# Weight-sum staging for the feed-forward blocks loaded straight from DRAM, with the scalar and vector engine order inside a block rearranged

A Trainium2 kernel in raw Bass, reviewed for correctness before it was run.

## The reference

~~~python
import jax, jax.numpy as jnp
from jax import lax
import numpy as np
D_MODEL = 1024
BATCH = 1
SEQ = 512
DEPTH = 2
DEC_BATCH = 8
DEC_SEQ = 1
PAST_LEN = 2048
PAGE_SIZE = 128
N_MIXERS = 2
N_HEADS = 8
QK_NOPE_DIM = 128
QK_ROPE_DIM = 64
QK_HEAD_DIM = QK_NOPE_DIM + QK_ROPE_DIM
V_HEAD_DIM = 128
Q_LORA_RANK = D_MODEL // 2
KV_LORA_RANK = D_MODEL // 4
ROPE_THETA = 10000.0
CONV_WIDTH = 3
D_FF = 2816
EPS = 1e-6
Q_BLOCK = 128
ATTN_SCALE = QK_HEAD_DIM ** -0.5
kernel_name = "hybrid_mla_shortconv_macaron_step"
def rmsnorm(x, g):
    xf = x.astype(jnp.float32)
    inv = lax.rsqrt(jnp.mean(xf * xf, axis=-1, keepdims=True) + EPS)
    return (xf * inv).astype(x.dtype) * g
def rope(x, pos):
    half = QK_ROPE_DIM // 2
    inv_freq = ROPE_THETA ** (-jnp.arange(half, dtype=jnp.float32) / half)
    ang = pos.astype(jnp.float32)[:, None] * inv_freq[None, :]
    shape = (ang.shape[0],) + (1,) * (x.ndim - 3) + (half,)
    cos = jnp.cos(ang).reshape(shape)
    sin = jnp.sin(ang).reshape(shape)
    x1 = x[..., :half].astype(jnp.float32)
    x2 = x[..., half:].astype(jnp.float32)
    return jnp.concatenate([x1 * cos - x2 * sin, x1 * sin + x2 * cos], axis=-1).astype(x.dtype)
def swiglu(h, wg, wu, wd):
    return (jax.nn.silu(h @ wg) * (h @ wu)) @ wd
def mla_project(h, pos, w_dq, q_a_norm, w_uq, w_dkv, kv_a_norm, q_norm):
    cq = rmsnorm(h @ w_dq, q_a_norm)
    q = jnp.einsum('btr,rhd->bthd', cq, w_uq)
    q = jnp.concatenate([q[..., :QK_NOPE_DIM], rope(q[..., QK_NOPE_DIM:], pos)], axis=-1)
    q = rmsnorm(q, q_norm)
    kv = h @ w_dkv
    lat = rmsnorm(kv[..., :KV_LORA_RANK], kv_a_norm)
    kr = rope(kv[..., KV_LORA_RANK:], pos)
    return q, lat, kr
def mla_keys(lat, kr, w_uk, k_norm):
    k_nope = jnp.einsum('...c,chd->...hd', lat, w_uk)
    k_rope = jnp.broadcast_to(kr[..., None, :], k_nope.shape[:-1] + (QK_ROPE_DIM,))
    return rmsnorm(jnp.concatenate([k_nope, k_rope], axis=-1), k_norm)
def mla_prompt(h, w_dq, q_a_norm, w_uq, w_dkv, kv_a_norm, q_norm, k_norm, w_uk, w_uv, w_o):
    b, s, _ = h.shape
    pos = jnp.arange(s, dtype=jnp.int32)
    q, lat, kr = mla_project(h, pos, w_dq, q_a_norm, w_uq, w_dkv, kv_a_norm, q_norm)
    k = mla_keys(lat, kr, w_uk, k_norm)
    v = jnp.einsum('bsc,chd->bshd', lat, w_uv)
    nb = s // Q_BLOCK
    kpos = jnp.arange(s, dtype=jnp.int32)
    def attend_block(args):
        qb, blk = args
        sc = jnp.einsum('bqhd,bkhd->bhqk', qb, k).astype(jnp.float32) * ATTN_SCALE
        qpos = blk * Q_BLOCK + jnp.arange(Q_BLOCK, dtype=jnp.int32)
        sc = jnp.where(kpos[None, :] <= qpos[:, None], sc, -jnp.inf)
        p = jax.nn.softmax(sc, axis=-1).astype(v.dtype)
        return jnp.einsum('bhqk,bkhd->bqhd', p, v)
    qblocks = q.reshape(b, nb, Q_BLOCK, N_HEADS, QK_HEAD_DIM).transpose(1, 0, 2, 3, 4)
    o = lax.map(attend_block, (qblocks, jnp.arange(nb, dtype=jnp.int32)))
    o = o.transpose(1, 0, 2, 3, 4).reshape(b, s, N_HEADS, V_HEAD_DIM)
    return jnp.einsum('bshv,hvd->bsd', o, w_o), lat, kr
def mla_sample(h, cache_latent, cache_krope, page_table,
               w_dq, q_a_norm, w_uq, w_dkv, kv_a_norm, q_norm, k_norm, w_uk, w_uv, w_o):
    ds = h.shape[1]
    pos = PAST_LEN + jnp.arange(ds, dtype=jnp.int32)
    q, lat_new, kr_new = mla_project(h, pos, w_dq, q_a_norm, w_uq, w_dkv, kv_a_norm, q_norm)
    kpos = jnp.arange(PAST_LEN + ds, dtype=jnp.int32)
    qpos = PAST_LEN + jnp.arange(ds, dtype=jnp.int32)
    mask = kpos[None, :] <= qpos[:, None]
    def one_seq(args):
        qs, pages, ln, kn = args
        lat_all = jnp.concatenate([cache_latent[pages].reshape(PAST_LEN, KV_LORA_RANK), ln], axis=0)
        kr_all = jnp.concatenate([cache_krope[pages].reshape(PAST_LEN, QK_ROPE_DIM), kn], axis=0)
        k = mla_keys(lat_all, kr_all, w_uk, k_norm)
        sc = jnp.einsum('qhd,khd->hqk', qs, k).astype(jnp.float32) * ATTN_SCALE
        sc = jnp.where(mask[None], sc, -jnp.inf)
        p = jax.nn.softmax(sc, axis=-1).astype(lat_all.dtype)
        o_lat = jnp.einsum('hqk,kc->qhc', p, lat_all)
        return jnp.einsum('qhc,chd->qhd', o_lat, w_uv)
    o = lax.map(one_seq, (q, page_table, lat_new, kr_new))
    return jnp.einsum('bshv,hvd->bsd', o, w_o), lat_new, kr_new
def short_conv(h, buf, w_conv_in, conv_w, w_conv_out):
    t = h.shape[1]
    bcx = h @ w_conv_in
    gb = bcx[..., :D_MODEL]
    gc = bcx[..., D_MODEL:2 * D_MODEL]
    xv = bcx[..., 2 * D_MODEL:]
    u = gc * xv
    u_ext = jnp.concatenate([buf, u], axis=1)
    y = sum(conv_w[j] * u_ext[:, j:j + t] for j in range(CONV_WIDTH))
    return (gb * y) @ w_conv_out, u_ext[:, -(CONV_WIDTH - 1):]
def setup_inputs(seed: int = 0) -> dict:
    key = jax.random.key(seed)
    ks = iter(jax.random.split(key, 40))
    f32 = jnp.float32
    def w(shape, fan_in):
        return jax.random.normal(next(ks), shape, f32) * (fan_in ** -0.5)
    def gain(shape):
        return 1.0 + 0.05 * jax.random.normal(next(ks), shape, f32)
    n_pages = PAST_LEN // PAGE_SIZE
    n_used = DEC_BATCH * n_pages
    n_pool = (n_used * 5) // 4
    x_prompt = jax.random.normal(next(ks), (BATCH, SEQ, D_MODEL), f32)
    x_sample = jax.random.normal(next(ks), (DEC_BATCH, DEC_SEQ, D_MODEL), f32)
    cache_latent = jax.random.normal(next(ks), (n_pool, PAGE_SIZE, KV_LORA_RANK), f32)
    cache_krope = jax.random.normal(next(ks), (n_pool, PAGE_SIZE, QK_ROPE_DIM), f32)
    state_conv = jax.random.normal(next(ks), (DEC_BATCH, CONV_WIDTH - 1, D_MODEL), f32)
    page_table = jax.random.permutation(next(ks), n_pool)[:n_used].reshape(DEC_BATCH, n_pages).astype(jnp.int32)
    return {
        "x_prompt": x_prompt, "x_sample": x_sample,
        "cache_latent": cache_latent, "cache_krope": cache_krope, "state_conv": state_conv,
        "page_table": page_table,
        "norm_ffn1": gain((DEPTH, D_MODEL)),
        "w_ffn1_gate": w((DEPTH, D_MODEL, D_FF), D_MODEL),
        "w_ffn1_up": w((DEPTH, D_MODEL, D_FF), D_MODEL),
        "w_ffn1_down": w((DEPTH, D_FF, D_MODEL), D_FF),
        "norm_mix": gain((DEPTH, D_MODEL)),
        "norm_ffn2": gain((DEPTH, D_MODEL)),
        "w_ffn2_gate": w((DEPTH, D_MODEL, D_FF), D_MODEL),
        "w_ffn2_up": w((DEPTH, D_MODEL, D_FF), D_MODEL),
        "w_ffn2_down": w((DEPTH, D_FF, D_MODEL), D_FF),
        "w_dq": w((D_MODEL, Q_LORA_RANK), D_MODEL),
        "q_a_norm": gain((Q_LORA_RANK,)),
        "w_uq": w((Q_LORA_RANK, N_HEADS, QK_HEAD_DIM), Q_LORA_RANK),
        "w_dkv": w((D_MODEL, KV_LORA_RANK + QK_ROPE_DIM), D_MODEL),
        "kv_a_norm": gain((KV_LORA_RANK,)),
        "q_norm": gain((QK_HEAD_DIM,)),
        "k_norm": gain((QK_HEAD_DIM,)),
        "w_uk": w((KV_LORA_RANK, N_HEADS, QK_NOPE_DIM), KV_LORA_RANK),
        "w_uv": w((KV_LORA_RANK, N_HEADS, V_HEAD_DIM), KV_LORA_RANK),
        "w_o_attn": w((N_HEADS, V_HEAD_DIM, D_MODEL), N_HEADS * V_HEAD_DIM),
        "w_conv_in": w((D_MODEL, 3 * D_MODEL), D_MODEL),
        "conv_w": w((CONV_WIDTH, D_MODEL), CONV_WIDTH),
        "w_conv_out": w((D_MODEL, D_MODEL), D_MODEL),
    }
def reference(x_prompt, x_sample, cache_latent, cache_krope, state_conv, page_table,
              norm_ffn1, w_ffn1_gate, w_ffn1_up, w_ffn1_down, norm_mix, norm_ffn2,
              w_ffn2_gate, w_ffn2_up, w_ffn2_down,
              w_dq, q_a_norm, w_uq, w_dkv, kv_a_norm, q_norm, k_norm, w_uk, w_uv, w_o_attn,
              w_conv_in, conv_w, w_conv_out):
    xp, xs = x_prompt, x_sample
    mla_w = (w_dq, q_a_norm, w_uq, w_dkv, kv_a_norm, q_norm, k_norm, w_uk, w_uv, w_o_attn)
    for i in range(DEPTH):
        xp = xp + 0.5 * swiglu(rmsnorm(xp, norm_ffn1[i]), w_ffn1_gate[i], w_ffn1_up[i], w_ffn1_down[i])
        xs = xs + 0.5 * swiglu(rmsnorm(xs, norm_ffn1[i]), w_ffn1_gate[i], w_ffn1_up[i], w_ffn1_down[i])
        hp = rmsnorm(xp, norm_mix[i])
        hs = rmsnorm(xs, norm_mix[i])
        if i % N_MIXERS == 0:
            mp, lat_p, kr_p = mla_prompt(hp, *mla_w)
            ms, lat_s, kr_s = mla_sample(hs, cache_latent, cache_krope, page_table, *mla_w)
        else:
            zero_buf = jnp.zeros((hp.shape[0], CONV_WIDTH - 1, D_MODEL), hp.dtype)
            mp, conv_p = short_conv(hp, zero_buf, w_conv_in, conv_w, w_conv_out)
            ms, conv_s = short_conv(hs, state_conv, w_conv_in, conv_w, w_conv_out)
        xp = xp + mp
        xs = xs + ms
        xp = xp + 0.5 * swiglu(rmsnorm(xp, norm_ffn2[i]), w_ffn2_gate[i], w_ffn2_up[i], w_ffn2_down[i])
        xs = xs + 0.5 * swiglu(rmsnorm(xs, norm_ffn2[i]), w_ffn2_gate[i], w_ffn2_up[i], w_ffn2_down[i])
    return (xp, xs, lat_p, kr_p, conv_p, lat_s, kr_s, conv_s)
_drawn_inputs = setup_inputs
def setup_inputs(seed=0):
    import zlib
    import numpy as np
    out = dict(_drawn_inputs(seed))
    spreads = {}
    factors = {'q_a_norm': 5.504, 'q_norm': 5.68, 'k_norm': 5.401}
    for name, (base, spread) in spreads.items():
        noise = np.random.default_rng([zlib.crc32(name.encode()), seed]).standard_normal(out[name].shape)
        drawn = base * np.exp(spread * noise) if base else spread * noise
        out[name] = __import__('jax').numpy.asarray(drawn.astype(out[name].dtype))
    for name, factor in factors.items():
        out[name] = (out[name] * factor).astype(out[name].dtype)
    return out
~~~

## The kernel before

This version passed the check below.

Parts that the change does not touch are left out, as marked.

~~~python
from contextlib import ExitStack
import numpy as np
import concourse.bass as bass
from concourse import mybir
F32 = mybir.dt.float32
F32R = mybir.dt.float32r
I32 = mybir.dt.int32
ALU = mybir.AluOpType
ACT = mybir.ActivationFunctionType
AX = mybir.AxisListType
P = 128
D = 1024
KD = D // P
SEQ = 512
QT = SEQ // P
DEC = 8
T = SEQ + DEC
HALF = T // 2
FF = 2816
NF = FF // P
H = 8
NOPE = 128
ROPE = 64
RH = ROPE // 2
HD = NOPE + ROPE
VD = 128
QR = 512
KQ = QR // P
CL = 256
KC = CL // P
PAST = 2048
PAGE = 128
PAGES = PAST // PAGE
POOL = 160
EPS = 1e-6
ATTN_SCALE = HD ** -0.5
THETA = 10000.0
NEG = -1e30
CONV = 3
RAW = 4
UC = 1024
PAIRS = (4, 4, 3)
BASES = (0, 8, 16)
BLOCKS = 38
LOADS = 66
PARTS = 248
ADDS = 4
KH = KD // 2
W = UC // 2
EA, EB, OA, OB, M0, M2, M1, M3 = range(8)
MIX = 8 * HALF
SET = 7 * HALF
NT = QT + 1
ROW = CL + 2 + ROPE
ONE = CL
KR = CL + 2
QUAD = 32
GROUPS = P // QUAD
XHALF = D // 2
XG, XS = 0, 72
def col0(i):
    return DEC + P * i if i < QT else 0
def width(i):
    return P if i < QT else DEC
def cols(t, start, n):
# ... lines 66 to 68 left out
class Unit:
    in_parts = ()
    blocks_after = ()
    def __init__(self, base, it=0, step=0):
        assert step % RAW == 0
        self.raw = base + LOADS * sum(1 for q in Unit.blocks_after if q <= base)
        self.slot, self.half = self.raw % RAW, base % 2
        self.n = base + step * it
        self.turns = turns(self.raw) + (step // RAW) * it
        self.at = self.raw + step * it
class Chain:
    def __init__(self, eng, sem):
# ... lines 81 to 85 left out
def build(nc, a, out, stages=("ffn0", "mla", "ffn1", "ffn2", "conv", "ffn3")):
    ctx = ExitStack()
    with ctx:
        def sb(name, shape, dt=F32, scope=ctx):
            return scope.enter_context(nc.sbuf_tensor(name, shape, dt))
        def sem(name):
            return ctx.enter_context(nc.semaphore(name))
        ps = ctx.enter_context(nc.psum_tensor("ps", [P, 8, 512], F32))
        xT = sb("xT", [P, KD * T])
        raw = sb("raw", [P, RAW, UC])
        w_hi = sb("w_hi", [P, 2, UC], F32R)
        w_lo = sb("w_lo", [P, 2, UC], F32R)
# ... lines 98 to 120 left out
        with ExitStack() as z:
            z.enter_context(nc.sbuf_tensor("pair1_space", [P, 2 * SET], F32))
            scaled1 = sb("scaled1", [P, 2, MIX], F32, z)
        with ExitStack() as z:
# ... lines 125 to 128 left out
            z.enter_context(nc.sbuf_tensor("sqb_space", [P, 8 * T], F32))
            k_nat = sb("k_nat", [P, QT, H * NOPE], F32, z)
        ctx.enter_context(nc.sbuf_tensor("h_space", [P, 2 * KD * T], F32))
        with ExitStack() as m:
# ... lines 133 to 138 left out
            with ExitStack() as r:
                last2_hi = sb("last2_hi", [P, 6 * T], F32R, r)
                last2_lo = sb("last2_lo", [P, 6 * T], F32R, r)
                r.enter_context(nc.sbuf_tensor("before_state", [P, 4 * SET - 12 * T], F32))
                st_nat = sb("st_nat", [2 * DEC, D], F32, r)
            with ExitStack() as r:
                r.enter_context(nc.sbuf_tensor("pair2_space", [P, 2 * SET], F32))
# ... lines 146 to 155 left out
            m.enter_context(nc.sbuf_tensor("h2_space", [P, 2 * KD * T], F32))
            hs = sb("hs", [P, KH, 2, SET], F32R, m)
            wsum63 = sb("wsum63", [P, 2 * W], F32, m)
            wsum75 = sb("wsum75", [P, 2 * W], F32, m)
# ... lines 160 to 173 left out
        with ExitStack() as m:
# ... lines 175 to 181 left out
            m.enter_context(nc.sbuf_tensor("q_space", [P, 3 * H // 2 * T], F32))
# ... lines 183 to 223 left out
            m.enter_context(nc.sbuf_tensor("k_space", [P, (3 * H // 2 + 8) * SEQ], F32))
# ... lines 225 to 239 left out
            m.enter_context(nc.sbuf_tensor("late_space", [P, 6 * T * 2 + KC * H * NOPE], F32))
# ... lines 241 to 252 left out
            nb = sb("nb", [P, QT * H], F32, m)
            sums = sb("sums", [P, QT * H], F32, m)
            rs = sb("rs", [P, QT * H], F32, m)
            kr_newT = sb("kr_newT", [ROPE, DEC], F32, m)
# ... lines 257 to 263 left out
        first_added, tile_added = sem("first_added"), sem("tile_added")
        sums_in, sums_added = sem("sums_in"), sem("sums_added")
        x_in, small_in, consts_made = [sem("x_in0"), sem("x_in1")], sem("small_in"), sem("consts_made")
        xt_made, gains_made, small_T, xs_made = sem("xt_made"), sem("gains_made"), sem("small_T"), sem("xs_made")
        GAINS_T, STATE_T, TAIL_T = 1, 2, 3
        more_in, h_dec_made = sem("more_in"), sem("h_dec_made")
        XS_COPIED, XS_ROUNDED = 1, 2
# ... lines 271 to 279 left out
        WUK_IN, WUV_IN = 16, 32
        SUMS_COPIED, KR_NEW_COPIED = 1, 2
# ... lines 282 to 322 left out
        CONSTS_MADE, STATE_COPIED = 1, 2
# ... lines 324 to 329 left out
        ALL = ("ffn0", "mla", "ffn1", "ffn2", "conv", "ffn3")
        GAIN = [ALL.index(s) for s in stages]
        FFN_NORM = [stages.index(f"ffn{i}") if f"ffn{i}" in stages else None for i in range(4)]
        MLA_NORM, CONV_NORM = (stages.index(s) if s in stages else None for s in ("mla", "conv"))
        ROW_USE = {}
        CQ, KV, UQ, UK, UV, WO = 0, 4, 8, 14, 16, 18
        plan, u = [], 0
        NU = {"ffn": 2, "mla": 26, "conv": 4 * KD}
# ... lines 338 to 342 left out
        LAST_UNIT = u
        Unit.blocks_after = tuple(u0 + 2 for s, u0 in plan if s[:3] == "ffn")
        Unit.in_parts = tuple(Unit(u0 + UQ + j).raw for s, u0 in plan if s == "mla" for j in range(6))
        def slot0_free(n):
            return KD * n + 5
        def slot(s):
            return ps[:, 2 * s:2 * s + 2, 0:HALF]
        def two(ap):
            return ap.rearrange("p (b n) -> p b n", b=2)
        halves = raw[:].rearrange("p r (h c) -> p (r h) c", h=2)
        ffns = [(s, u0) for s, u0 in plan if s[:3] == "ffn"]
        FFN_AT = {int(s[-1]): k for k, (s, _) in enumerate(ffns)}
        FFNS_BEFORE = lambda n: len([s for s in stages[:n] if s[:3] == "ffn"])
        ORDER = ([("T", 0, 0), ("C", 0, 1), ("C", 0, 2)] + [("S", 0, y) for y in range(3, 8)] + [("S", 1, 0)]
                 + [("D", 0, y) for y in range(4)] + [("S", 1, y) for y in range(1, 8)] + [("S", 2, 0)]
                 + [("D", 1, y) for y in range(4)] + [("S", 2, y) for y in range(1, 6)] + [("P", 2, y) for y in range(8)])
        SIZE = {"T": 0, "C": 6, "S": 8, "D": 8, "P": 2}
        size_of = lambda z: SIZE[z[0]] + (2 if z[0] == "P" and z[2] < 2 else 0)
        GATE, UP = 0, 2
        M12, M63, M75, M4 = 0, 2, 4, 6
        RING = 6
        C1_B, C1_D, C1_MADE, C2_MADE = range(1, ADDS + 1)
        TILES, PAIRS_ALL, LAST = NF, sum(PAIRS), 6
        BLOCKS_S = sum(1 for z in ORDER if z[0] in "SD")
        PLAIN0 = 3 + BLOCKS_S
        class Block:
            def __init__(self, at, b):
                self.at, self.b, self.idx = at, b, PLAIN0 * at + b
                self.kind, self.c, y = ORDER[b]
                self.stage, self.u0 = stages.index(ffns[at][0]), ffns[at][1]
                self.after_mla = self.stage - 1 == MLA_NORM
                self.out, self.gated, self.plain = self.kind == "D", self.kind in "TCS", self.kind == "P"
                self.width = UC // 2
                if self.out:
                    self.d, self.o = y, KD * at + KD // 2 * self.c + y
                elif self.plain:
                    self.j = y
                else:
# ... lines 381 to 383 left out
                    self.f = BASES[2] + y if self.c == 2 else BASES[self.c] + y // 2 + y % 2 * PAIRS[self.c]
                    self.last = self.c == 2
                self.local = sum(size_of(z) for z in ORDER[:b])
                self.p = PARTS * at + self.local
# ... lines 388 to 391 left out
                self.slots = (self.bank // 2, self.bank // 2 + 1)
                self.raw = Unit(self.u0).raw + min(2 * b, PLAIN0 + b)
                self.loads = 1 if self.plain else 2
            def end(self, q, n=1):
                return self.p + q + n
            def raw_slot(self, j):
                return (self.raw + j) % RAW
            def raw_row(self, j):
                return raw[:, self.raw_slot(j), 0:2 * self.width]
            def raw_half(self, j, h):
                return raw[:, self.raw_slot(j), h * self.width:(h + 1) * self.width]
            def side(self):
                return slice(2 * self.odd * HALF, 2 * (self.odd + 1) * HALF)
# ... lines 405 to 407 left out
            def third(self):
                return acc[:, self.b % 2 * HALF:(self.b % 2 + 1) * HALF]
            def sums(self):
                return (wsum75b, wsum75)[self.b % 2]
            def second(self):
                x = OB if self.odd else EB
                return mixes[:, x * HALF:(x + 1) * HALF]
            def loaded(self, eng, j):
                eng.wait_ge(weights_in[self.raw_slot(j)], 16 * turns(self.raw + j))
            def slot_free(self, act, q, n=2):
                last = self.local + q + n
                if last <= 2:
                    if self.at:
                        act.wait_ge(part_used, self.p - self.local)
                elif last <= 4:
                    act.wait_ge(unit_used, self.u0 + 1)
                elif self.b == 3 and q == M75:
# ... lines 425 to 433 left out
        def raw_free(sp, r):
            kind, who, j = owners[r - RAW]
            if kind == "unit":
                sp.wait_ge(unit_lo_made, who + 1)
            elif who.kind == "C":
                sp.wait_ge(part_lo_made, who.done if j else who.end(GATE, 2))
            elif who.plain:
# ... lines 441 to 444 left out
        def load_unit(sp, un, src, n, shape):
            if not isinstance(un.n, int):
                sp.wait_ge(unit_lo_made, un.n - RAW + 1)
            elif un.at >= RAW:
                raw_free(sp, un.at)
            dst = raw[:, un.slot, 0:n].rearrange("p (k c) -> p k c", k=shape)
            sp.dma_start(dst, src).then_inc(weights_in[un.slot], 16)
        def split_hi(act, un, n=UC, dst=None):
            act.wait_ge(weights_in[un.slot], 16 * un.turns)
            if not (isinstance(un.n, int) and un.n < 2):
                act.wait_ge(unit_used, un.n - 1)
            src = raw[:, un.slot, 0:n]
            if dst is not None:
                src = src.rearrange("p (k c) -> p k c", k=KC)
            nc.scalar.copy(w_hi[:, un.half, 0:n] if dst is None else dst, src).then_inc(unit_hi_made, 1)
        def split_lo(dve, un, n=UC, dst=None):
            dve.wait_ge(unit_hi_made, un.n + 1)
            src = raw[:, un.slot, 0:n]
            if dst is None:
                nc.vector.tensor_tensor(w_lo[:, un.half, 0:n], src, w_hi[:, un.half, 0:n],
# ... lines 465 to 538 left out
        HI, LO = (w_hi, x_hi), (w_lo, x_lo)
        def ring(parts, bk, q, n=1):
            s = (4 + bk.local + q - q % 2) % RING
            w = parts[0][:, s // 2] if s < 4 else parts[1]
            o = s % 2 * W + q % 2 * bk.width
            return w[:, o:o + n * bk.width]
        def first_hi(act, bk):
            bk.loaded(act, 0)
            bk.slot_free(act, M12)
            nc.scalar.copy(ring(HI, bk, M12, 2), bk.raw_row(0)).then_inc(part_hi_made, 2)
# ... lines 549 to 552 left out
        def up_hi(act, bk):
            bk.loaded(act, 1)
            bk.slot_free(act, UP)
            nc.scalar.copy(ring(HI, bk, UP, 2), bk.raw_row(1)).then_inc(part_hi_made, bk.size - UP)
# ... lines 557 to 566 left out
            nc.vector.tensor_tensor(ring(LO, bk, M63, 2), wsum63[:], ring(HI, bk, M63, 2),
                                    ALU.subtract).then_inc(part_lo_made, 2)
        def m75_hi(act, bk):
            act.wait_ge(sums_added, 16 * (bk.s + 1))
            bk.slot_free(act, M75)
            nc.scalar.copy(ring(HI, bk, M75, 2), bk.sums()[:]).then_inc(part_hi_made, 2)
        def m75_lo(dve, bk):
            dve.wait_ge(part_hi_made, bk.end(M75, 2))
            nc.vector.tensor_tensor(ring(LO, bk, M75, 2), bk.sums()[:], ring(HI, bk, M75, 2),
                                    ALU.subtract).then_inc(part_lo_made, 2)
        def m4_hi(act, bk):
            bk.loaded(act, 1)
            bk.slot_free(act, M4)
            nc.scalar.copy(ring(HI, bk, M4), bk.raw_half(1, 1)).then_inc(part_hi_made, 2)
        def m4_lo(dve, bk):
            dve.wait_ge(part_hi_made, bk.done)
            nc.vector.tensor_tensor(ring(LO, bk, M4), bk.raw_half(1, 1), ring(HI, bk, M4), ALU.subtract).then_inc(part_lo_made, 2)
        def plain_hi(act, bk):
            act.wait_ge(weights_in[bk.raw_slot(0)], 16 * turns(bk.raw))
            act.wait_ge(part_used, bk.p - 4)
            w = LAST * P
            nc.scalar.copy(ring(HI, bk, 0, 2)[:, 0:w], raw[:, bk.raw_slot(0), 0:w]).then_inc(part_hi_made, bk.size)
        def plain_lo(dve, bk):
            dve.wait_ge(part_hi_made, bk.done)
            w = LAST * P
            nc.vector.tensor_tensor(ring(LO, bk, 0, 2)[:, 0:w], raw[:, bk.raw_slot(0), 0:w], ring(HI, bk, 0, 2)[:, 0:w],
                                    ALU.subtract).then_inc(part_lo_made, bk.size)
        def sums_begin(sp, bk):
            for j in range(2):
                bk.loaded(sp, j)
            if bk.b == 4:
                sp.wait_ge(set_made, own_sets(bk.at, KH))
                sp.wait_ge(part_used, blocks[bk.at][2].done)
            elif bk.b > 4:
                sp.wait_ge(part_lo_made, blocks[bk.at][bk.b - 2].end(M75, 2))
            r = bk.raw_slot(0)
            sp.dma_start(bk.sums()[:].rearrange("p (h c) -> p h c", h=2), raw[:, r:r + 2, 0:bk.width]).then_inc(sums_in, 16)
        def weight_sums(pool, bk):
            g1, g2 = bk.raw_half(0, 0), bk.raw_half(0, 1)
            w = bk.width
            s6, s3, s5 = wsum63[:, 0:w], wsum63[:, w:2 * w], bk.sums()[:, w:2 * w]
            ahead = blocks[bk.at][bk.b - 1] if bk.b > 3 else blocks[bk.at - 1][PLAIN0 - 1] if bk.at else None
            pool.wait_ge(sums_in, 16 * (bk.s + 1))
            pool.dma_start(bk.sums()[:], bk.raw_row(1), accum_op=ALU.add).then_inc(sums_added, 16)
            if ahead:
                pool.wait_ge(part_lo_made, ahead.end(M63, 2))
            pool.wait_ge(sums_added, 16 * (bk.s + 1))
            nc.gpsimd.tensor_tensor(s6, s5, g1, ALU.add).then_inc(sums_made, 1)
            pool.wait_ge(sums_made, 2 * bk.s + 1)
            nc.gpsimd.tensor_tensor(s3, s6, g2, ALU.add).then_inc(sums_made, 1)
        def part_of(f, x, n=1):
            return f[:, x * HALF:(x + n) * HALF]
        def scaled_dve(dve, at, k):
            bk = blocks[at][0]
            f = scaled(at)[:, k % 2]
            if k >= 2:
                dve.wait_ge(set_made, own_sets(at, k - 1))
            for x, y in ((EA, k), (OA, k + KH)):
                g = KD * GAIN[bk.stage] + y
                ins = nc.vector.scalar_tensor_tensor(out=part_of(f, x, 2), in0=xT[:, y * T:(y + 1) * T],
                                                     scalar=gain[:, g:g + 1], in1=inv[:], op0=ALU.mult, op1=ALU.mult)
            ins.then_inc(mixed, 1)
        def mix(dve, f, done):
            dve.wait_ge(mixed, done)
            ea = part_of(f, EA).unsqueeze(1).to_broadcast([P, 2, HALF])
            nc.vector.tensor_tensor(two(part_of(f, M0, 2)), two(part_of(f, EB, 2)), ea, ALU.subtract).then_inc(mixed, 1)
            for x, y, z in ((M1, M0, OA), (M3, M1, OB)):
                done += 1
                dve.wait_ge(mixed, done)
                nc.vector.scalar_tensor_tensor(out=part_of(f, x), in0=part_of(f, y), scalar=-1.0, in1=part_of(f, z),
                                               op0=ALU.mult, op1=ALU.subtract).then_inc(mixed, 1)
        MIXED = 4 * KH + 3 * 8
        def set_mix(dve, at, k):
            mix(dve, scaled(at)[:, k % 2], MIXED * at + 4 * k + 1)
        def pairs_mixed(at, y):
            return MIXED * at + 4 * KH + 3 * (y - PAIRS_ALL * at)
        def set_hi(act, at, k):
            act.wait_ge(mixed, MIXED * at + 4 * (k + 1))
# ... lines 645 to 648 left out
        def own_sets(at, k):
            return (KH + 2 * 8 + LAST) * at + k
        def pair_sets(at, y):
            return own_sets(at, KH) + 2 * (y - PAIRS_ALL * at)
        def pairs_read(eng, bk):
            if bk.last and bk.pos > 1:
                eng.wait_ge(set_made, pair_sets(bk.at, PAIRS_ALL * bk.at + 8) + bk.pos - 1)
            elif bk.last:
                eng.wait_ge(set_made, pair_sets(bk.at, PAIRS_ALL * bk.at + 8))
            elif bk.pair > PAIRS_ALL * bk.at:
                eng.wait_ge(set_made, pair_sets(bk.at, bk.pair))
            elif bk.at:
                eng.wait_ge(set_made, own_sets(bk.at, 0))
        def pair_mix(dve, bk):
            dve.wait_ge(hid_made, bk.t + 1)
            pairs_read(dve, bk)
# ... lines 665 to 680 left out
        def kept_tile(bk):
            own = blocks[bk.at]
            old = own[bk.b - 1]
            if bk.b == 3:
                return own[1]
            if old.kind == "S":
                return old if (old.pos if old.last else old.odd) else None
            if bk.kind == "S" and bk.last:
                return next(z for z in own if z.kind == "S" and z.last)
            return None
        def ffn_sp(sp, i, u0):
            at = FFN_AT[i]
            gw = gate_w[i].rearrange("(k p) f -> p k f", p=P)
            uw = up_w[i].rearrange("(k p) f -> p k f", p=P)
            dw = down_w[i].rearrange("(k p) d -> p k d", p=P)
            for j in range(2):
                if u0 + j:
                    load_unit(sp, Unit(u0 + j), (gw, uw)[j][:, :, 0:P], UC, KD)
            for bk in blocks[at][1:]:
                for j in range(bk.loads):
                    if bk.raw + j >= RAW:
                        raw_free(sp, bk.raw + j)
                    if bk.plain:
                        src = dw[:, BASES[2]:BASES[2] + LAST, bk.j * P:(bk.j + 1) * P]
                        dst = raw[:, bk.raw_slot(0), 0:LAST * P].rearrange("p (k c) -> p k c", c=P)
                        sp.dma_start(dst, src).then_inc(weights_in[bk.raw_slot(0)], 16)
                        continue
                    if bk.out:
                        k0, d0 = BASES[bk.c], (2 * bk.d + j) * P
                        src = dw[:, k0:k0 + KD, d0:d0 + P]
                    else:
                        src = (gw, uw)[j][:, :, bk.f * P:(bk.f + 1) * P]
                    sp.dma_start(bk.raw_row(j).rearrange("p (k c) -> p k c", c=P), src).then_inc(weights_in[bk.raw_slot(j)], 16)
                if bk.kind in "SD":
                    sums_begin(sp, bk)
        def ffn_pool(pool, i):
            for bk in blocks[FFN_AT[i]][3:PLAIN0]:
                weight_sums(pool, bk)
        def ffn_pe(pe, i, u0):
            at = FFN_AT[i]
            n = blocks[at][0].stage
            hh, hl = own_h(n)
            for j in range(2):
                un = Unit(u0 + j)
                pe.wait_ge(unit_lo_made, un.n + 1)
                if j == 0 and n:
                    pe.wait_ge(x_ready, slot0_free(n))
                elif j == 1 and n == 0:
                    pe.wait_ge(x_ready, 4)
                for k in range(KD):
                    if j == 0:
                        pe.wait_ge(h_ready, KD * n + k + 1)
                    if n == 0 and j == 0 and k in (2, 3):
                        turn_x(pe, k + 4)
                    mm = product(j, *w_unit(un, k), hh, hl, k, k == 0, k == KD - 1)
                mm.then_inc(unit_used, 1)
                if j == 0 and n:
                    norm_pe(pe, n)
                if j == 0 and n - 1 == CONV_NORM:
                    tails_pe(pe)
            def banks_free(bk):
                old = blocks[at][bk.b - 2]
# ... lines 743 to 746 left out
            def tile_half(bk, s, q, h):
                hi, lo = ring(HI, bk, q + h), ring(LO, bk, q + h)
                for k in range(KH):
                    kc = slice(k * P, (k + 1) * P)
                    mm = product(s, hi[:, kc], lo[:, kc], hh, hl, KH * h + k, h == 0 and k == 0, h == 1 and k == KH - 1)
                return mm
            def plain_tile(bk):
                first = bk.b == 1
                if not first:
                    pe.wait_ge(added, ADDS * blocks[at][bk.b - 2].idx + C1_MADE)
                elif n == 0:
# ... lines 758 to 762 left out
                for h in range(2):
                    tile_half(bk, bk.slots[0], GATE, h).then_inc(part_used, 1)
                    if n == 0 and first and h == 0:
                        norm_pe(pe, n)
                if not first:
                    banks_free(bk)
                else:
# ... lines 770 to 779 left out
            def half_product(bk, q, bank, x, start):
                hi, lo = ring(HI, bk, q), ring(LO, bk, q)
                o = ps[:, bk.bank + bank, 0:HALF]
                goes_on = not start
                xc = slice((x - EB) * HALF, (x - EB + 1) * HALF)
                for k in range(KH):
                    kc = slice(k * P, (k + 1) * P)
                    if bk.b == 3 and q == M12:
# ... lines 788 to 790 left out
                    nc.tensor.matmul(o, hi[:, kc], ml[:, xc], start=False, stop=False, skip_group_check=goes_on)
                    mm = nc.tensor.matmul(o, lo[:, kc], mh[:, xc], start=False, stop=k == KH - 1, skip_group_check=goes_on)
                return mm
            A, B, C, E = 0, 1, 2, 3
# ... lines 795 to 825 left out
            for bk in blocks[at][1:]:
                if bk.kind == "C":
                    plain_tile(bk)
                elif bk.plain:
# ... lines 830 to 832 left out
        def ffn_act(act, i, u0):
            at = FFN_AT[i]
            own = blocks[at]
            n = own[0].stage
            more = n + 1 < len(stages)
            def silu(bk):
                act.wait_ge(added, ADDS * bk.idx + C1_MADE)
                if bk.t:
                    act.wait_ge(hid_made, bk.t)
                nc.scalar.activation(sq[:], gate_t[:], ACT.Silu).then_inc(silu_made, 1)
            def keep_first(bk):
                old = own[bk.b - 1]
                act.wait_ge(part_used, bk.end(M12))
                if old.out:
                    act.wait_ge(first_added, old.o + 1)
                else:
                    act.wait_ge(silu_made, old.t + 1)
                nc.scalar.copy(gate_t[:, HALF:], ps[:, bk.bank, 0:HALF]).then_inc(kept, 1)
            def keep_second(bk):
                act.wait_ge(part_used, bk.end(M63))
                nc.scalar.copy(gate_t[:, 0:HALF], ps[:, bk.bank, 0:HALF]).then_inc(kept, 1)
            def keep_third(bk):
                act.wait_ge(part_used, bk.end(M75))
                nc.scalar.copy(bk.third(), ps[:, bk.bank, 0:HALF]).then_inc(kept, 1)
            def block(bk):
                nxt, done = own[bk.b + 1], kept_tile(bk)
                m75_hi(act, bk)
                keep_first(bk)
                m4_hi(act, bk)
                if done:
                    last_hi(act, done) if done.last else pair_hi(act, done)
                keep_second(bk)
                plain_hi(act, nxt) if nxt.plain else first_hi(act, nxt)
                keep_third(bk)
                if not nxt.plain:
                    m63_hi(act, nxt)
                if bk.gated:
                    silu(bk)
            if n - 1 == CONV_NORM:
                tails_act(act)
            first_hi(act, own[1])
            up_hi(act, own[1])
            norm_act(act, n)
            silu(own[0])
            set_hi(act, at, 0)
            first_hi(act, own[2])
            silu(own[1])
            set_hi(act, at, 1)
            up_hi(act, own[2])
            first_hi(act, own[3])
            set_hi(act, at, 2)
            silu(own[2])
            set_hi(act, at, 3)
            m63_hi(act, own[3])
            if n - 1 == CONV_NORM:
                act.wait_ge(stores, 16 * 3)
            for bk in own[3:PLAIN0]:
                block(bk)
            down = own[PLAIN0:]
# ... lines 892 to 903 left out
        def ffn_dve(dve, i, u0, step):
# ... lines 905 to 931 left out
            def second_made(bk):
                dve.wait_ge(part_used, bk.end(M12, 2))
                dve.wait_ge(kept, 3 * bk.s + 1)
                nc.vector.tensor_tensor(gate_t[:, HALF:], gate_t[:, HALF:], bank(bk, 1), ALU.add).then_inc(added, 1)
            def first_begun(bk):
                dve.wait_ge(part_used, bk.end(M63, 2))
                dve.wait_ge(kept, 3 * bk.s + 2)
# ... lines 939 to 955 left out
            def first_out(bk):
                x = xT[:, 2 * bk.d * T:(2 * bk.d + 1) * T]
                if bk.c:
                    dve.wait_ge(first_added, bk.o - 3)
                else:
                    dve.wait_ge(x_ready, KD * (n + 1))
                dve.wait_ge(added, ADDS * bk.idx + C1_MADE)
                nc.vector.tensor_tensor(x, x, gate_t[:], ALU.add).then_inc(first_added, 1)
            def second_out(bk):
                x0 = (2 * bk.d + 1) * T
                xa, xb = xT[:, x0:x0 + HALF], xT[:, x0 + HALF:x0 + T]
                if bk.c:
                    dve.wait_ge(tile_added, bk.o - 3)
                dve.wait_ge(added, ADDS * bk.idx + C2_MADE)
                nc.vector.tensor_tensor(xa, xa, bk.third(), ALU.subtract)
                dve.wait_ge(part_used, bk.done)
                nc.vector.tensor_tensor(xb, xb, bank(bk, 0), ALU.subtract).then_inc(tile_added, 1)
            def after(bk):
                if bk.out:
                    second_out(bk)
                else:
                    hid(bk)
            def block(bk):
                old, nxt, done = own[bk.b - 1], own[bk.b + 1], kept_tile(bk)
                early = bk.b > 3
                if early:
                    after(old)
                    if done and not done.last:
                        pair_mix(dve, done)
                m75_lo(dve, bk)
                second_made(bk)
                m4_lo(dve, bk)
                if not early:
                    pair_mix(dve, done)
                    first_begun(bk)
                    pair_lo(dve, done)
                    first_lo(dve, nxt)
                    plain_hid(old)
                else:
                    if done:
                        last_lo(dve, done) if done.last else pair_lo(dve, done)
                    first_begun(bk)
                    plain_lo(dve, nxt) if nxt.plain else first_lo(dve, nxt)
                first_made(bk)
                up_made(bk)
                if bk.out:
                    first_out(bk)
                if not nxt.plain:
                    m63_lo(dve, nxt)
            if n - 1 == CONV_NORM:
                tails_dve(dve)
            if n:
                first_lo(dve, own[1])
            norm_dve(dve, n, False)
            if n:
                up_lo(dve, own[1])
            dve.wait_ge(inv_made, ROW_USE[n] + 1)
            dve.wait_ge(gains_made, 1 + (n > 0))
            scale_gate(own[0])
            scaled_dve(dve, at, 0)
            set_mix(dve, at, 0)
            plain_hid(own[0])
            scale_gate(own[1])
            scaled_dve(dve, at, 1)
            first_lo(dve, own[2])
            set_mix(dve, at, 1)
            set_lo(dve, at, 0)
            set_lo(dve, at, 1)
            up_lo(dve, own[2])
# ... lines 1025 to 1059 left out
        def add_pe(pe, u0, n, mh, ml, operand=None, ahead=0):
            def tile(j, it):
# ... lines 1062 to 1067 left out
                for k in range(KD):
                    if operand is not None and j == 0 and k in (0, KD - 1):
                        pe.wait_ge(operand, KD - 1 if k == 0 else KD)
                    mm = product(j, *w_unit(un, k), mh, ml, k, k == 0, k == KD - 1)
# ... lines 1072 to 1240 left out
        QSLOT = (3, 0, 1)
        KB = (6, 7, 0, 1, 2, 3)
        XB, ZB = 4, 5
        J_V = 2 * NT
        J_KT = J_V + 2 * QT
        J_END = J_KT + 3 * QT
        Z_QS, Z_FOLD, Z_QA, Z_KR, Z_NEW = P, P + H * DEC, 2 * P, 3 * P, 3 * P + 2 * DEC
# ... lines 1248 to 1271 left out
        def mla_sp(sp, u0):
# ... lines 1273 to 1293 left out
            for j in range(6):
# ... lines 1295 to 1297 left out
                for k in range(KQ):
                    dst = raw[:, un.slot, k * 2 * P:(k + 1) * 2 * P].rearrange("p (h c) -> p h c", h=4 if j < 2 else 2)
                    sp.dma_start(dst, src[:, k]).then_inc(weights_in[un.slot], 16)
            for g in range(2):
# ... lines 1302 to 1310 left out
            def sequence(b, s, used=None):
                cache = (cache0, cache1)[s]
                for p in range(PAGES):
                    row = a["page_table"][b:b + 1, p:p + 1] if isinstance(b, int) else a["page_table"][bass.ds(b, 1), p:p + 1]
                    page = sp.value_load(row, min_val=0, max_val=POOL - 1)
                    if p == 0 and used is not None:
                        sp.wait_ge(pv_made, used)
                        sp.wait_ge(cache_ones[s], 1)
# ... lines 1319 to 1611 left out
        def prompt_act(act, rope_key, key):
            def exp(s):
# ... lines 1614 to 1618 left out
                nc.scalar.activation(probs(s, 0, nk), ps[:, i, 0:nk], ACT.Exp, bias=nb[:, s:s + 1],
                                     scale=qs[:, i, h:h + 1], accum_out=sums[:, s:s + 1]).then_inc(exp_made, 1)
            def keep(e):
                act.wait_ge(p_turned, e + 1)
# ... lines 1623 to 1627 left out
            for s in range(QT * H + 3):
# ... lines 1629 to 1631 left out
                if s < QT * H:
                    exp(s)
                if not turned_first and 2 <= s < QT * H + 2:
                    keep(s - 2)
                if s >= 7 and (s - 7) % 4 == 0:
# ... lines 1637 to 1649 left out
        def prompt_dve(dve, step, rope_key, query, key):
            def scale(e):
                nk = (e % QT + 1) * P
                dve.wait_ge(exp_made, e + 1)
                step.link(nc.vector.reciprocal(rs[:, e:e + 1], sums[:, e:e + 1]))
                nc.vector.tensor_scalar(probs(e, 0, nk), probs(e, 0, nk), rs[:, e:e + 1], None, ALU.mult).then_inc(pn_made, 1)
            for s in range(QT * H + 1):
# ... lines 1657 to 1679 left out
        AHEAD, O_DEC = 2, 6
        MLA_UNIT = dict(plan).get("mla", 0)
        SPAN = ((0, 384), (384, 384), (768, 264))
        def key_bank(t, g):
            return 7 - t if isinstance(g, int) and g < 2 else 6 + t % 2
        def decode_pe(pe):
# ... lines 1686 to 1709 left out
            def turn_out(cnt, bank):
# ... lines 1711 to 1715 left out
                nc.tensor.matmul(ps[:, bank, o + KC * H:o + (KC + 1) * H], ones[:], own_den[:],
                                 start=True, stop=True).then_inc(ol_turned, 1)
            def pair(it, last):
                first = isinstance(it, int) and it == 0
                for s in range(2):
# ... lines 1721 to 1791 left out
        def decode_act(act):
# ... lines 1793 to 1820 left out
            def kr_hi(s, q, it):
                cache = (cache0, cache1)[s]
                act.wait_ge(cache_in[s][q], 128 * (it + 1))
                nc.scalar.copy(kr_pair[:, 4 * q:4 * q + 4, 0:ROPE], cache[:, 4 * q:4 * q + 4, KR:KR + ROPE]).then_inc(kr_hi_made, 1)
            def pair(it, last):
                first = isinstance(it, int) and it == 0
                for s in range(2):
# ... lines 1828 to 1848 left out
            nc.scalar.copy(hv_hi[:, :, 0:DEC], ps[:, O_DEC, 0:H * DEC].rearrange("p (h b) -> p h b", h=H)).then_inc(o_hi_made, 1)
        def decode_pool(pool):
            pool.wait_ge(mx_made, 1)
            nc.gpsimd.partition_all_reduce(mxa[:], mx8[:], P, bass.bass_isa.ReduceOp.max).then_inc(mxa_made, 1)
            pool.wait_ge(s_new_read, 1)
            with pool.Fori(2, DEC + 1) as count:
                pool.wait_ge(s_new_read, 1)
                pool.wait_ge(mx_made, count)
                nc.gpsimd.partition_all_reduce(mxa[:], mx8[:], P, bass.bass_isa.ReduceOp.max).then_inc(mxa_made, 1)
        def decode_dve(dve, step):
# ... lines 1859 to 1883 left out
            def softmax_part(s, cnt, t, g, o=0):
# ... lines 1885 to 1911 left out
                if t == 11:
# ... lines 1913 to 1918 left out
                    nc.vector.tensor_tensor(dst, src, rden[:].unsqueeze(1).to_broadcast([P, KC, H]), ALU.mult).then_inc(oT_made, 1)
            def pair(it, last):
                first = isinstance(it, int) and it == 0
                for s in range(2):
# ... lines 1923 to 2254 left out
        def start_sp(sp):
            sp.dma_start(ident[:], a["ident"]).then_inc(small_in, 16)
            for c in range(2):
# ... lines 2258 to 2260 left out
                if c == 0:
                    sp.dma_start(raw[:, 0, :].rearrange("p (k c) -> p k c", k=KD),
                                 gate_w[0].rearrange("(k p) f -> p k f", p=P)[:, :, 0:P]).then_inc(weights_in[0], 16)
        def start_pool(pool):
            step = Chain(pool, pool_step)
            step.link(nc.gpsimd.memset(ones[:], 1.0))
# ... lines 2267 to 2367 left out
        STORES = 3 * ("conv" in stages)
# ... lines 2369 to 2389 left out
        def end_sp(sp):
            for t in range(NT):
                for c in y_copied:
                    sp.wait_ge(c, t + 1)
                dst = (out["y_prompt"][0, t * P:(t + 1) * P, :] if t < QT
                       else out["y_sample"].rearrange("b o d -> (b o) d"))
                sp.dma_start(dst, y_nat[0:width(t), t % 2, :]).then_inc(y_out[t % 2], 16)
            sp.wait_ge(y_out[0], 48)
            sp.wait_ge(y_out[1], 32)
# ... lines 2399 to 2412 left out
        @block.gpsimd
        def _(pool):
            start_pool(pool)
            for s, _u0 in plan:
# ... lines 2417 to 2454 left out
_INS = ["x_prompt", "x_sample", "cache_latent", "cache_krope", "state_conv", "page_table",
# ... lines 2456 to 2458 left out
_OUTS = [("y_prompt", (1, SEQ, D)), ("y_sample", (DEC, 1, D)),
# ... lines 2460 to 2469 left out
def prepare(nc, inputs, stages=None):
# ... lines 2471 to 2474 left out
    for name, value in given.items():
        value = np.ascontiguousarray(value)
        arrays[f"in_{name}"] = value
        a[name] = nc.dram_tensor(f"in_{name}", value.shape, mybir.dt.from_np(value.dtype), kind="ExternalInput").ap()
    for name, shape in _OUTS:
        out[name] = nc.dram_tensor(f"out_{name}", shape, F32, kind="ExternalOutput").ap()
# ... lines 2481 to 2493 left out
~~~

## The change

Each Strassen-style feed-forward block needs the sums g1+u1 and u1+u2 of its weight halves. The copy that seeds them now comes directly from DRAM, one half per weight row and issued right after that row's load, so the sync engine no longer waits for the rows to land before copying inside SBUF. Pool takes over the wait for the rows and then accumulates as before. On the scalar and vector engines, the second partial product is kept and added before the pair split, so that the tensor engine gets its bank back sooner.

~~~diff
--- before.py
+++ after.py
@@ -590,24 +590,24 @@
             dve.wait_ge(part_hi_made, bk.done)
             w = LAST * P
             nc.vector.tensor_tensor(ring(LO, bk, 0, 2)[:, 0:w], raw[:, bk.raw_slot(0), 0:w], ring(HI, bk, 0, 2)[:, 0:w],
                                     ALU.subtract).then_inc(part_lo_made, bk.size)
-        def sums_begin(sp, bk):
-            for j in range(2):
-                bk.loaded(sp, j)
+        def sums_begin(sp, bk, w, j):
             if bk.b == 4:
                 sp.wait_ge(set_made, own_sets(bk.at, KH))
                 sp.wait_ge(part_used, blocks[bk.at][2].done)
             elif bk.b > 4:
                 sp.wait_ge(part_lo_made, blocks[bk.at][bk.b - 2].end(M75, 2))
-            r = bk.raw_slot(0)
-            sp.dma_start(bk.sums()[:].rearrange("p (h c) -> p h c", h=2), raw[:, r:r + 2, 0:bk.width]).then_inc(sums_in, 16)
+            dst = bk.sums()[:, j * bk.width:(j + 1) * bk.width].rearrange("p (k c) -> p k c", c=P)
+            sp.dma_start(dst, w[:, 0:KH, :]).then_inc(sums_in, 16)
         def weight_sums(pool, bk):
             g1, g2 = bk.raw_half(0, 0), bk.raw_half(0, 1)
             w = bk.width
             s6, s3, s5 = wsum63[:, 0:w], wsum63[:, w:2 * w], bk.sums()[:, w:2 * w]
             ahead = blocks[bk.at][bk.b - 1] if bk.b > 3 else blocks[bk.at - 1][PLAIN0 - 1] if bk.at else None
-            pool.wait_ge(sums_in, 16 * (bk.s + 1))
+            for j in range(2):
+                bk.loaded(pool, j)
+            pool.wait_ge(sums_in, 32 * (bk.s + 1))
             pool.dma_start(bk.sums()[:], bk.raw_row(1), accum_op=ALU.add).then_inc(sums_added, 16)
             if ahead:
                 pool.wait_ge(part_lo_made, ahead.end(M63, 2))
             pool.wait_ge(sums_added, 16 * (bk.s + 1))
@@ -710,10 +710,10 @@
                         src = dw[:, k0:k0 + KD, d0:d0 + P]
                     else:
                         src = (gw, uw)[j][:, :, bk.f * P:(bk.f + 1) * P]
                     sp.dma_start(bk.raw_row(j).rearrange("p (k c) -> p k c", c=P), src).then_inc(weights_in[bk.raw_slot(j)], 16)
-                if bk.kind in "SD":
-                    sums_begin(sp, bk)
+                    if bk.kind in "SD":
+                        sums_begin(sp, bk, src, j)
         def ffn_pool(pool, i):
             for bk in blocks[FFN_AT[i]][3:PLAIN0]:
                 weight_sums(pool, bk)
         def ffn_pe(pe, i, u0):
@@ -858,11 +858,11 @@
                 nxt, done = own[bk.b + 1], kept_tile(bk)
                 m75_hi(act, bk)
                 keep_first(bk)
                 m4_hi(act, bk)
+                keep_second(bk)
                 if done:
                     last_hi(act, done) if done.last else pair_hi(act, done)
-                keep_second(bk)
                 plain_hi(act, nxt) if nxt.plain else first_hi(act, nxt)
                 keep_third(bk)
                 if not nxt.plain:
                     m63_hi(act, nxt)
@@ -979,23 +979,24 @@
                 old, nxt, done = own[bk.b - 1], own[bk.b + 1], kept_tile(bk)
                 early = bk.b > 3
                 if early:
                     after(old)
-                    if done and not done.last:
-                        pair_mix(dve, done)
                 m75_lo(dve, bk)
                 second_made(bk)
-                m4_lo(dve, bk)
                 if not early:
+                    m4_lo(dve, bk)
                     pair_mix(dve, done)
                     first_begun(bk)
                     pair_lo(dve, done)
                     first_lo(dve, nxt)
                     plain_hid(old)
                 else:
+                    if done and not done.last:
+                        pair_mix(dve, done)
+                    m4_lo(dve, bk)
+                    first_begun(bk)
                     if done:
                         last_lo(dve, done) if done.last else pair_lo(dve, done)
-                    first_begun(bk)
                     plain_lo(dve, nxt) if nxt.plain else first_lo(dve, nxt)
                 first_made(bk)
                 up_made(bk)
                 if bk.out:
~~~

## The check

The check is the build for the chip, then a run in the instruction-level simulator with its race detector on. The run must end, and the outputs must be finite and agree with the reference within bounds. The ways it can end:

A. it passes
B. a data race: two accesses to the same memory (SBUF, PSUM or DRAM) that nothing orders, a PSUM bank conflict among them
C. a semaphore race: a wait that different increments can meet, or an increment or clear that is not ordered with a wait and can change what the wait sees
D. deadlock or hang: instructions wait on each other for ever, whether the build finds the cycle, the simulator stops, or the run times out
E. NaN or inf turns up in an output or on the way
F. wrong values: finite, but they differ from the reference by more than the check allows
G. a read of memory that was never written or still holds another tile's data, or an access out of bounds
H. the build refuses the kernel: no space, an operand or instruction that the hardware rules do not allow, or a check of the builder such as low-precision accumulation
I. the chip stops the program with an error

## The review, before the run

**Layout of the new copies.** Before, `raw[:, r:r + 2, 0:bk.width]` put row 0's first half and row 1's first half into the sums. A row is 8 chunks of 128 columns, so its first 512 columns are chunks 0..3. `w[:, 0:KH, :]` with KH = 4 is exactly those chunks. The destination `[j * bk.width:(j + 1) * bk.width]` has 4×128 = 512 columns. The same holds for D blocks, where `src = dw[:, k0:k0 + KD, d0:d0 + P]`. Plain blocks `continue` first, so `src` is always the block's own. All are F32, and the values are unchanged.

**Counts on `sums_in`.** Each S or D block now issues two DMAs of 16, and Pool waits for `32 * (bk.s + 1)`. That is 27 blocks per stage and four stages, ending at 3456. Both halves are needed to reach the value.

A DMA of block b+1 may be issued while block b's are unfinished. `part_lo_made` at `blocks[b-2].end(M75, 2)` orders only buffers of the same parity. The old code had that overlap too, on the same queue with one semaphore, and it passed. The new increments also all come from the sync queue in issue order.

**Raw rows.** Pool reads `raw_row(1)`, g1 and g2, and now waits with `bk.loaded(pool, j)` for both rows. A refill of a row must already follow Pool's reads, through `sums_made`, `sums_added` and the low parts. So the new waits on `weights_in` cannot meet a later turn's increment. The old SBUF copy's reads of the rows are gone.

**Reuse of the sums buffers.** For b > 4, `m75_lo` of b-2 comes after `m75_hi`, after `sums_added`, and after `m63_lo`, which needs Pool's read of s5. For b = 4 the explicit waits on `own_sets(bk.at, KH)` and `blocks[bk.at][2].done` remain.

**b = 3 deserves the least trust.** It has no wait of its own in `sums_begin`, and it lost `loaded(sp, j)`. What remains for j = 0 is `raw_free`: block 3's row 0 reuses block 1's row 0, so SP waits for `who.end(GATE, 2)`, which is `first_lo(own[1])`. Before, it effectively also followed `up_lo(own[1])`, after the first gate product.

- Previous feed-forward stage: its last use of `wsum75` is earlier in vector program order. Safe.
- MLA overlays: `wsum75` shares memory with MLA's scope. `first_lo` needs `first_hi`, which follows all of MLA's scalar work. The last tensor-engine reads should be closed by the residual adds, which the split of h for the next stage needs before `up_hi` can run.
- Stage 0: inputs still being transposed could matter only if they lie under `wsum75`. That allocation is not shown, but the scalar splits should precede `first_hi`.

**SP deadlock.** SP now waits between loading row 0 and row 1. For b > 4, row 1 reuses b-2's row 1, whose last use `m4_lo` comes after `m75_lo`, so the new wait is never the later one. For b = 4, own sets and block 2's products need rows of blocks 0 to 3 only. Safe.

**Scalar against vector order.**
- Scalar is now m75_hi, keep_first, m4_hi, keep_second, pair_hi, first_hi.
- Vector is m75_lo, second_made, pair_mix, m4_lo, first_begun, pair_lo, first_lo.
- `keep_second` needs only the tensor engine's M63, and `pair_hi` needs `pair_mix`, which precedes `first_begun`. No cycle.
- At b = 3, `pair_mix` still precedes `first_begun`, and `pair_lo` follows.
- D blocks always get None from `kept_tile`. Pair 3 is finished in block 8 and D starts at 9; the second chunk's last pair is finished in block 20 and D starts at 21. So M63 never waits on a set that its own block makes.
- The orders of `kept`, `added`, `mixed` and `set_made` increments are unchanged.

**`gate_t` and PSUM.** `keep_first` still waits for `first_added` or `silu_made` before either half is overwritten. `pair_hi` and `pair_lo` handle the mixed sets, apart from the bank and `gate_t`. The bank is released through the same counts, only earlier.

**Numerics and uninitialised reads.** Both halves of the sums are written before the accumulate. Nothing new is read unwritten.

Chances: A 0.75, B 0.10, C 0.06, D 0.04, E 0.01, F 0.02, G 0.01, H 0.01, I 0.00.
Forecast: A.

## The result

The version failed with a semaphore race.

~~~text
SemaphoreRace: SP (I-79) increments semaphore 118:sums_in from 32 to 48 and is not ordered after Pool (I-3094)'s wait for it >= 32, which can be met by SP (I-74) (incremented it to 32) and also by this update: on hardware the wait may pass after either.
~~~

## The repair

A later version passed the same check. Against the failing version:

~~~diff
--- before.py
+++ after.py
@@ -591,18 +591,20 @@
             w = LAST * P
             nc.vector.tensor_tensor(ring(LO, bk, 0, 2)[:, 0:w], raw[:, bk.raw_slot(0), 0:w], ring(HI, bk, 0, 2)[:, 0:w],
                                     ALU.subtract).then_inc(part_lo_made, bk.size)
         def sums_begin(sp, bk, w, j):
             if bk.b == 4:
                 sp.wait_ge(set_made, own_sets(bk.at, KH))
                 sp.wait_ge(part_used, blocks[bk.at][2].done)
             elif bk.b > 4:
                 sp.wait_ge(part_lo_made, blocks[bk.at][bk.b - 2].end(M75, 2))
+            if bk.s:
+                sp.wait_ge(sums_added, 16 * bk.s)
             dst = bk.sums()[:, j * bk.width:(j + 1) * bk.width].rearrange("p (k c) -> p k c", c=P)
             sp.dma_start(dst, w[:, 0:KH, :]).then_inc(sums_in, 16)
         def weight_sums(pool, bk):
             g1, g2 = bk.raw_half(0, 0), bk.raw_half(0, 1)
             w = bk.width
             s6, s3, s5 = wsum63[:, 0:w], wsum63[:, w:2 * w], bk.sums()[:, w:2 * w]
             ahead = blocks[bk.at][bk.b - 1] if bk.b > 3 else blocks[bk.at - 1][PLAIN0 - 1] if bk.at else None
             for j in range(2):
                 bk.loaded(pool, j)
@@ -692,33 +694,35 @@
             at = FFN_AT[i]
             gw = gate_w[i].rearrange("(k p) f -> p k f", p=P)
             uw = up_w[i].rearrange("(k p) f -> p k f", p=P)
             dw = down_w[i].rearrange("(k p) d -> p k d", p=P)
             for j in range(2):
                 if u0 + j:
                     load_unit(sp, Unit(u0 + j), (gw, uw)[j][:, :, 0:P], UC, KD)
             for bk in blocks[at][1:]:
                 for j in range(bk.loads):
+                    if j and bk.kind in "SD":
+                        for w, k in enumerate((gw, uw)):
+                            sums_begin(sp, bk, dw[:, BASES[bk.c]:BASES[bk.c] + KD, (2 * bk.d + w) * P:(2 * bk.d + w + 1) * P]
+                                       if bk.out else k[:, :, bk.f * P:(bk.f + 1) * P], w)
                     if bk.raw + j >= RAW:
                         raw_free(sp, bk.raw + j)
                     if bk.plain:
                         src = dw[:, BASES[2]:BASES[2] + LAST, bk.j * P:(bk.j + 1) * P]
                         dst = raw[:, bk.raw_slot(0), 0:LAST * P].rearrange("p (k c) -> p k c", c=P)
                         sp.dma_start(dst, src).then_inc(weights_in[bk.raw_slot(0)], 16)
                         continue
                     if bk.out:
                         k0, d0 = BASES[bk.c], (2 * bk.d + j) * P
                         src = dw[:, k0:k0 + KD, d0:d0 + P]
                     else:
                         src = (gw, uw)[j][:, :, bk.f * P:(bk.f + 1) * P]
                     sp.dma_start(bk.raw_row(j).rearrange("p (k c) -> p k c", c=P), src).then_inc(weights_in[bk.raw_slot(j)], 16)
-                    if bk.kind in "SD":
-                        sums_begin(sp, bk, src, j)
         def ffn_pool(pool, i):
             for bk in blocks[FFN_AT[i]][3:PLAIN0]:
                 weight_sums(pool, bk)
         def ffn_pe(pe, i, u0):
             at = FFN_AT[i]
             n = blocks[at][0].stage
             hh, hl = own_h(n)
             for j in range(2):
                 un = Unit(u0 + j)
~~~

## Which parts matter

Each of these was run through the same check:

- only the part of the repair at lines 600 to 600 (from `dst = bk.sums()[:, j * bk.width:(j + 1) * bk.width].rearrange("p (k c)`) of the failing version: passed the check
- only the part of the repair at lines 701 to 701 (from `if bk.raw + j >= RAW:`) of the failing version: failed with a data race ("RaceCondition: Single-core race (core 0) / WRITE(wsum75) without proper synchronization with prior op WRITE(wsum75) that updates sums_in to 16, but this WRITE only waited on sums_in >= 0. Both are SDMA packets (numbered per (queue, engine) ring, over the whole run, in the order their producers registered them): prior is packets on HWDGE queue of SP (qSPDynamicHW) engines 0,1,2,3,4,5,6,7,8,9,10,11,12,13,14,15 (#16 on engine 0); current is packets on HWDGE queue of SP (qSPDynamicHW) engines 0,1,2,3,4,5,6,7,8,9,10,11,12,13,14,15 (#17 on engine 0): same ring")
- only the part of the repair at lines 714 to 715 (from `if bk.kind in "SD":`) of the failing version: deadlocked ("DeadlockException: Deadlock detected! / simulate(): machine quiescent with 5 timeline(s) still parked — deadlock: /   core 0 I-22681: parked on SemWait { wait: SyncWait { sync_type: semaphore, id: 110, ant_name: Some("sums_made"), wait_mode: sem_ge_imm, wait_value: Some(2), wait_reg: None }, receive_overhead_ns: 4 }")

## Why

**The fault.** Every copy into the sums buffers signals one semaphore: `sp.dma_start(dst, w[:, 0:KH, :]).then_inc(sums_in, 16)`. After the change a block issues two of them, and Pool waits for `pool.wait_ge(sums_in, 32 * (bk.s + 1))`. That wait is sound only if no copy of the next block can count before both copies of this block have. Nothing in the lines shown ensures this.

**The trip in the message.** The counts 32 and 48 place it at the start of the run.
- Block b = 3 of the first feed-forward stage (s = 0) issues two copies, 0 to 16 and 16 to 32. I-74 is the second.
- Block b = 4, j = 0 then emits five SP instructions: one wait from `raw_free`, the load of row 0, the wait on `set_made`, the wait on `part_used`, and the copy. That makes the copy I-79, which takes the count from 32 to 48.

None of those waits follows Pool's wait for 32:
- The `raw_free` wait concerns block 2, whose row 0 is being replaced.
- `set_made` and `part_used` concern the activation sets and block 2's products. Some vector-engine lines that make sets are left out, but the tool reports that no order results.

So counts from block 4's copy can stand in for missing ones of block 3's, and 32 can be reached while one of block 3's copies is still in flight. Pool would then accumulate into a half of `wsum75` that has not fully landed. What lands later would overwrite what was added there.

For b > 4 the printed wait is on block b-2, so the lines shown leave the same gap between neighbouring blocks. The tool stopped at the first.

**Why the version before passed.** It also overlapped blocks on one semaphore, but SP first ran `bk.loaded(sp, j)` for both rows. Those rows were queued on the SP queue after the previous block's sums copy. All these transfers span 128 partitions, so by the Trainium skill's "DMA: Bandwidth & Descriptors" each uses all 16 engines. The same page says an increment lands only after every earlier write from that engine.

Waiting for block 4's rows therefore implied that block 3's copy had already counted. Moving the waits to Pool removed that hidden order. This is inference; no run isolates it.

**The repair.** The cure is
`if bk.s:`
`sp.wait_ge(sums_added, 16 * bk.s)`.
`sums_added` reaches `16 * bk.s` only when the previous block's accumulate has completed, and Pool issues that accumulate after its wait on `sums_in`. So every increment for block s follows Pool's wait for block s-1. Within a block, the wait can then be met only by both copies. The ordering is real, not a silencing of the check. This part alone passed.

**What the cure does not need.** The rest of the repair moves both copies to between the two row loads.
- Its inserted loop alone leaves the old calls in place, so halves are copied twice. The run failed with a write against a write on `wsum75`.
- Its deletion alone leaves no copy at all. Pool never passes `sums_in`, never increments `sums_made`, and the run deadlocked with a waiter parked on `sums_made` at 2.

Both failures are artefacts of applying half of a move. The new order of `keep_second`, `pair_mix`, `m4_lo` and `first_begun` stayed as it was and passed.

**Not settled.** The runs do not show whether restoring `bk.loaded(sp, j)` on SP, or the whole move without the new wait, would have been enough (neither was run), nor how often the wait would pass early.

## On a chip

Yes, it could do harm: Pool's wait could pass on the next block's completions, and the accumulate would then work on unfinished sums, which could give wrong weight sums with no error. The Trainium skill's "DMA: Bandwidth & Descriptors" describes this for two DMAs in flight on one semaphore and reports stale data on trn2. This kernel was not run on a chip.

## The review in hindsight

The review reached the right place and closed it wrongly. Under `sums_in` it noted that a copy of block b+1 may be issued while block b's are unfinished, and that the `part_lo_made` wait "orders only buffers of the same parity". That is the race.

It dismissed it with "The old code had that overlap too, on the same queue with one semaphore, and it passed. The new increments also all come from the sync queue in issue order." Two things were assumed there. Issue order was taken for completion order, which does not hold across 16 engines that finish independently. And the old pass was carried over without asking which old line earned it. The deleted `bk.loaded(sp, j)` stood before the old copy in `sums_begin` and made SP wait for transfers queued behind the previous copy. The review considered that deletion only for the reuse of `wsum75` at b = 3.

"Both halves are needed to reach the value" also fails on numbers: with b = 4's first copy issued, up to 48 counts can be outstanding against a wait for 32, so counts of block 4 can replace some of block 3's.

The readings of layout, raw rows and engine order met no contradiction in the runs. C received 0.06.

## What to carry to other kernels

When several DMAs share one completion semaphore, list for each wait every increment that may be in flight when it is evaluated. If the next round's first increment can stand in for a missing one, an order is missing; here the cure was to make the issuer first wait for something that follows the consumer's wait. When a change removes a wait or moves it to another engine, ask what else it ordered, including earlier transfers on the same queue. A pass of the old version says nothing about an order that the change took away.
